# A change to a kernel

A Trainium2 kernel in Tile. Each change is traced through the code before it is run; then its result is given, and at the end why.

## The inputs

From the reference program:

~~~python
D_MODEL = 1024
BATCH = 1
SEQ = 256
DEPTH = 2
HEAD_DIM = 64
N_MOBA_HEADS = D_MODEL // (2 * HEAD_DIM)
N_DSA_HEADS = D_MODEL // (2 * HEAD_DIM)
MOBA_WIDTH = N_MOBA_HEADS * HEAD_DIM
DSA_WIDTH = N_DSA_HEADS * HEAD_DIM
MIX_WIDTH = MOBA_WIDTH + DSA_WIDTH
ROPE_THETA = 500000.0
ROPE_DIM = HEAD_DIM // 4
MOBA_BLOCK = 256
MOBA_TOPK = 3
MOBA_Q_CHUNK = 32
N_IDX_HEADS = 8
IDX_DIM = 64
DSA_TOPK = 256
DSA_Q_CHUNK = 64
D_FF = 2816
CONV_WIDTH = 3
NORM_EPS = 1e-6
N_MOD = 6
PROJ_WIDTH = 3 * MOBA_WIDTH + 3 * DSA_WIDTH + N_IDX_HEADS * IDX_DIM + IDX_DIM + N_IDX_HEADS
kernel_name = "moba_dsa_hymba_hybrid_block"
_drawn_inputs = setup_inputs
def setup_inputs(seed: int = 0) -> dict:
    key = jax.random.key(seed)
    ks = jax.random.split(key, 20)
    f32 = jnp.float32
    nrm = lambda k, shape, s: jax.random.normal(k, shape, f32) * s
    return {
        "x": nrm(ks[0], (BATCH, SEQ, D_MODEL), 1.0),
        "c": nrm(ks[1], (BATCH, D_MODEL), 1.0),
        "w_ada": nrm(ks[2], (DEPTH, D_MODEL, N_MOD * D_MODEL), 0.5 * D_MODEL ** -0.5),
        "b_ada": nrm(ks[3], (DEPTH, N_MOD * D_MODEL), 0.02),
        "g_pre_mix": 1.0 + nrm(ks[4], (DEPTH, D_MODEL), 0.02),
        "w_in": nrm(ks[5], (DEPTH, D_MODEL, PROJ_WIDTH), D_MODEL ** -0.5),
        "g_moba_out": 1.0 + nrm(ks[6], (DEPTH, MOBA_WIDTH), 0.1),
        "g_dsa_out": 1.0 + nrm(ks[7], (DEPTH, DSA_WIDTH), 0.1),
        "w_out": nrm(ks[8], (DEPTH, MIX_WIDTH, D_MODEL), MIX_WIDTH ** -0.5),
        "g_post_mix": 1.0 + nrm(ks[9], (DEPTH, D_MODEL), 0.02),
        "g_pre_ffn": 1.0 + nrm(ks[10], (DEPTH, D_MODEL), 0.02),
        "w_up_act": nrm(ks[11], (DEPTH, D_MODEL, D_FF), D_MODEL ** -0.5),
        "w_up_lin": nrm(ks[12], (DEPTH, D_MODEL, D_FF), D_MODEL ** -0.5),
        "w_conv": nrm(ks[13], (DEPTH, CONV_WIDTH, D_FF), CONV_WIDTH ** -0.5),
        "b_conv": nrm(ks[14], (DEPTH, D_FF), 0.02),
        "w_down": nrm(ks[15], (DEPTH, D_FF, D_MODEL), D_FF ** -0.5),
        "g_post_ffn": 1.0 + nrm(ks[16], (DEPTH, D_MODEL), 0.02),
    }
def setup_inputs(seed=0):
    import zlib
    import numpy as np
    out = dict(_drawn_inputs(seed))
    spreads = {}
    factors = {'g_post_mix': 5.087, 'g_pre_ffn': 4.181, 'b_conv': 5.425, 'g_post_ffn': 15.418}
    for name, (base, spread) in spreads.items():
        noise = np.random.default_rng([zlib.crc32(name.encode()), seed]).standard_normal(out[name].shape)
        drawn = base * np.exp(spread * noise) if base else spread * noise
        out[name] = __import__('jax').numpy.asarray(drawn.astype(out[name].dtype))
    for name, factor in factors.items():
        out[name] = (out[name] * factor).astype(out[name].dtype)
    return out
~~~

## The kernel

This version passes the check below.

~~~python
from contextlib import ExitStack
import numpy as np
import concourse.bass as bass
import concourse.tile as tile
from concourse import mybir
from concourse._compat import with_exitstack
from concourse.masks import make_identity
F32 = mybir.dt.float32
F32R = mybir.dt.float32r
BF = mybir.dt.bfloat16
AF = mybir.ActivationFunctionType
OP = mybir.AluOpType
AX = mybir.AxisListType
D = 1024
S = 256
DEPTH = 2
HD = 64
FF = 2816
NF = FF // 128
EPS = 1e-6
TOPK = 64
NEG = -1.0e30
FILL = -1.0e38
MARK = -3.0e38
_QI, _KI = 3072, 3584
CHUNKS = [
    ("ia", list(range(_QI, _QI + 256)) + list(range(_KI, _KI + 36))),
    ("ib", list(range(_QI + 256, _QI + 512)) + list(range(_KI + 36, _KI + 72))),
] + [(n, list(range(512 * i, 512 * i + 512))) for i, n in enumerate(("mq", "mk", "mv", "dq", "dk", "dv"))]
CCOLS = dict(CHUNKS)
STREAM = DEPTH * (6 * D * D + D * 3656 + D * D + 3 * D * FF)
class Background:
    def __init__(self):
        self.chains = {}
    def add(self, chain, gen):
        self.chains.setdefault(chain, []).append([gen, 0])
    def tick(self):
        for c in list(self.chains.values()):
            if c:
                c[0][1] -= 1
                self._advance(c)
    def _advance(self, c):
        while c and c[0][1] <= 0:
            try:
                c[0][1] = next(c[0][0]) or 1
            except StopIteration:
                c.pop(0)
    def run(self, main):
        for _ in main:
            self.tick()
    def drain(self, *names):
        while any(self.chains.get(n) for n in names):
            self.tick()
@with_exitstack
def trunk(ctx: ExitStack, tc, plan, x, c, stream, small, rope, out):
    nc = tc.nc
    pool = lambda name, **k: ctx.enter_context(tc.tile_pool(name=name, **k))
    con = pool("con", bufs=1)
    wrk = pool("wrk", bufs=2)
    wts = pool("wts", bufs=4)
    ps = pool("ps", bufs=1, space=bass.MemoryType.PSUM)
    bg = Background()
    def bank(i):
        return ps.tile([128, 512], F32, name=f"b{i}", tag=f"b{i}")
    tps = {"free": [6, 7], "n": 0}
    def tp_bank():
        tps["n"] += 1
        return bank(tps["free"][tps["n"] % len(tps["free"])])
    def t2(dt=F32):
        return wrk.tile([128, 512], dt, name="t2", tag="t2", bufs=11)
    def big(name, dt=F32):
        return wrk.tile([128, 4, S], dt, name=name, tag="big", bufs=7)
    def tiny(n):
        return wrk.tile([128, n], F32, name=f"tiny{n}", tag=f"tiny{n}", bufs=8)
    st = {"off": 0, "behind": ()}
    def load(*units):
        n = sum(u[3] for u in units)
        t = wts.tile([128, 2048], F32, name="raw", tag="raw", bufs=6)
        nc.sync.dma_start(t[:, :n], bass.AP(tensor=stream.tensor, offset=stream.offset + st["off"],
                                            ap=[[n, 128], [1, n]]))
        st["off"] += 128 * n
        plan.append(units)
        r, o = [], 0
        for u in units:
            r.append(t[:, o:o + u[3]])
            o += u[3]
        return r
    def split(raw, where=None):
        n = raw.shape[-1]
        if where is None:
            hi = wts.tile([128, 1024], F32R, name="wh", tag="wh", bufs=5)
            lo = wts.tile([128, 1024], F32R, name="wl", tag="wl", bufs=5)
        else:
            hi = big("dh", F32R).rearrange("p a b -> p (a b)")
            lo = big("dl", F32R).rearrange("p a b -> p (a b)")
        with ExitStack() as behind:
            for ins in st["behind"]:
                behind.enter_context(tc.issue_after(ins))
            nc.scalar.activation(out=hi[:, :n], in_=raw, func=AF.Copy)
            nc.vector.tensor_tensor(out=lo[:, :n], in0=raw, in1=hi[:, :n].bitcast(F32), op=OP.subtract)
        return hi, lo
    xt = con.tile([128, 2, D], F32, name="xt")
    ct = con.tile([128, 8], F32, name="ct")
    smt = con.tile([128, DEPTH, 176], F32, name="smt")
    rt = con.tile([128, 2, 4, 16], F32, name="rt")
    nc.scalar.dma_start(ct, c.rearrange("b (p k) -> p (b k)", p=128))
    ident = con.tile([128, 128], F32, name="ident")
    make_identity(nc, ident)
    cs = con.tile([128, 8], F32, name="cs")
    nc.scalar.activation(out=cs, in_=ct, func=AF.Silu)
    cs32 = con.tile([128, 8, 32], F32, name="cs32")
    nc.vector.tensor_copy(cs32, cs[:, :, None].to_broadcast([128, 8, 32]))
    negi = con.tile([128, 128], BF, name="negi")
    nc.vector.tensor_scalar(out=negi, in0=ident, scalar1=NEG, scalar2=None, op0=OP.mult)
    late = con.tile([128, 256], F32, name="late")
    nc.gpsimd.memset(late, 0.0)
    nc.gpsimd.affine_select(out=late[:, 128:], in_=late[:, 128:], pattern=[[-1, 128]],
                            compare_op=OP.is_ge, fill=1.0, base=0, channel_multiplier=1)
    lateb = con.tile([128, 128], BF, name="lateb")
    nc.vector.tensor_copy(lateb, late[:, 128:])
    fill = con.tile([128, 256], F32, name="fill")
    nc.vector.tensor_scalar(out=fill, in0=late, scalar1=FILL, scalar2=None, op0=OP.mult)
    mhalf = con.tile([128, 1], F32, name="mhalf")
    nc.gpsimd.memset(mhalf, -0.5)
    mods = [con.tile([128, 48], F32, name=f"mod{l}") for l in range(DEPTH)]
    def scol(l, name):
        o = {"b_ada": 0, "g_pre_mix": 48, "g_pre_ffn": 56, "g_post_mix": 64, "g_post_ffn": 72,
             "g_moba": 80, "g_dsa": 84, "w0": 88, "w1": 110, "w2": 132, "bc": 154}[name]
        return smt[:, l, o:]
    def gemv(l, chunks, b, gap, first=0):
        nch = len(chunks)
        nk = 4 // nch
        p = bank(b)
        for i in range(8 // nk):
            r = load(("a", l, (chunks, i * nk, nk), 2048))[0]
            for k in range(nk):
                kt = i * nk + k
                for j in range(nch):
                    g = k * nch + j
                    nc.tensor.matmul(p[32 * g:32 * g + 32, :], lhsT=cs32[:, kt, :],
                                     rhs=r[:, 512 * g:512 * g + 512], start=i == 0, stop=i == 8 // nk - 1)
            if i >= first:
                yield gap
        e = t2()
        nc.scalar.activation(out=e, in_=p, func=AF.Copy)
        yield 2
        q = bank(b)
        for j in range(4):
            nc.tensor.transpose(q[:, 128 * j:128 * j + 128], e[:, 128 * j:128 * j + 128], ident)
        qv = q.rearrange("p (a g r) -> p g a r", a=4, g=4)[:, :, :, 0]
        m = mods[l][:, 4 * chunks[0]:4 * (chunks[-1] + 1)].rearrange("p (g a) -> p g a", a=4)
        bv = scol(l, "b_ada")[:, 4 * chunks[0]:4 * (chunks[-1] + 1)].rearrange("p (g a) -> p g a", a=4)
        nc.vector.tensor_tensor(out=m, in0=qv[:, :nch], in1=bv, op=OP.add)
        for k in range(1, nk):
            nc.vector.tensor_tensor(out=m, in0=qv[:, k * nch:(k + 1) * nch], in1=m, op=OP.add)
    def gemv_v(l, j0, j1, gap):
        for j in range(j0, j1, 2):
            r = load(("v_a", l, j, 2048))[0]
            for i in range(2):
                ri = r[:, 1024 * i:1024 * i + 1024]
                nc.vector.scalar_tensor_tensor(out=ri, in0=ri, scalar=1.0, in1=crow, op0=OP.mult, op1=OP.mult,
                                               accum_out=mods[l][:, j + i:j + i + 1])
                yield gap
        nc.vector.tensor_tensor(out=mods[l][:, j0:j1], in0=mods[l][:, j0:j1],
                                in1=scol(l, "b_ada")[:, j0:j1], op=OP.add)
    def pre_scale(l, which):
        a = wrk.tile([128, 8], F32, name="prescale", tag="prescale", bufs=2)
        o = 8 if which == "mix" else 32
        nc.vector.scalar_tensor_tensor(out=a, in0=mods[l][:, o:o + 8], scalar=1.0,
                                       in1=scol(l, "g_pre_" + which)[:, :8], op0=OP.add, op1=OP.mult)
        return a, mods[l][:, o - 8:o]
    def gate_rows(l, which):
        o = 16 if which == "mix" else 40
        gc = wrk.tile([128, 8], F32, name="gatecol", tag="gatecol", bufs=2)
        nc.vector.tensor_tensor(out=gc, in0=mods[l][:, o:o + 8],
                                in1=scol(l, "g_post_" + which)[:, :8], op=OP.mult)
        g = wrk.tile([128, D], F32, name="gate", tag="gate", bufs=1)
        spread(g, gc)
        return g
    def spread(rows, cols):
        for b in range(2):
            p = tp_bank()
            for j in range(4):
                k = 4 * b + j
                nc.tensor.transpose(p[:, 128 * j:128 * j + 128],
                                    cols[:, k:k + 1].to_broadcast([128, 128]), ident)
            nc.scalar.activation(out=rows[:, 512 * b:512 * b + 512], in_=p, func=AF.Copy)
    def rstd(parts, n):
        s = tiny(2)
        for i, a in enumerate(parts):
            junk = t2(BF)
            nc.scalar.activation(out=junk, in_=a, func=AF.Square, scale=float(n) ** -0.5,
                                 accum_out=s[:, i:i + 1])
        r = tiny(1)
        if len(parts) == 1:
            nc.gpsimd.tensor_scalar(out=r, in0=s[:, 0:1], scalar1=EPS, scalar2=None, op0=OP.add)
        else:
            nc.gpsimd.tensor_scalar(out=r, in0=s[:, 0:1], scalar1=s[:, 1:2], scalar2=EPS, op0=OP.add, op1=OP.add)
        r2 = tiny(1)
        nc.gpsimd.tensor_tensor(out=r2, in0=r, in1=mhalf, op=OP.pow)
        return r2
    def hT_tiles():
        return (wrk.tile([128, 8, S], F32R, name="hh", tag="hh", bufs=2),
                wrk.tile([128, 8, S], F32R, name="hl", tag="hl", bufs=2))
    def turn4(x, b):
        p = bank(b)
        for j in range(4):
            nc.tensor.transpose(p[:, 128 * j:128 * j + 128], x[:, 128 * j:128 * j + 128], ident)
        return p
    def to_T(p, t, k0, scale, bias, hh, hl, on_act=False):
        f = t2()
        for j in range(4):
            pj, fj = p[:, 128 * j:128 * j + 128], f[:, 128 * j:128 * j + 128]
            if on_act:
                a = nc.scalar.activation(out=fj, in_=pj, func=AF.Identity, scale=scale[:, j:j + 1],
                                     bias=bias[:, j:j + 1])
            elif bias is None:
                nc.vector.tensor_scalar(out=fj, in0=pj, scalar1=scale[:, j:j + 1], scalar2=None, op0=OP.mult)
            else:
                nc.vector.tensor_scalar(out=fj, in0=pj, scalar1=scale[:, j:j + 1],
                                        scalar2=bias[:, j:j + 1], op0=OP.mult, op1=OP.add)
        ks = slice(k0, k0 + 4)
        tt = slice(128 * t, 128 * t + 128)
        fv = f.rearrange("p (k t) -> p k t", k=4)
        if on_act:
            nc.vector.tensor_copy(hh[:, ks, tt], fv)
        else:
            a = nc.scalar.activation(out=hh[:, ks, tt], in_=fv, func=AF.Copy)
        d = nc.vector.tensor_tensor(out=hl[:, ks, tt], in0=fv, in1=hh[:, ks, tt].bitcast(F32), op=OP.subtract)
        return a.ins, d.ins
    def stat(t):
        return rstd([xt[:, t, :512], xt[:, t, 512:]], D)
    def norm_T(t, r, banks):
        xn = [t2(), t2()]
        for h in range(2):
            nc.vector.tensor_scalar(out=xn[h], in0=xt[:, t, 512 * h:512 * h + 512], scalar1=r, scalar2=None,
                                    op0=OP.mult)
        return [turn4(xn[h], banks[h]) for h in range(2)]
    def mod_T(p, t, scale, bias, hh, hl):
        i = [to_T(p[h], t, 4 * h, scale[:, 4 * h:], bias[:, 4 * h:], hh, hl, on_act=h == 1) for h in (1, 0)]
        return i[1][0], i[1][1]
    def residual(t, y, g):
        r = rstd(y, D)
        d = [t2(), t2()]
        for h in range(2):
            nc.vector.tensor_tensor(out=d[h], in0=y[h], in1=g[:, 512 * h:512 * h + 512], op=OP.mult)
        yield
        for h in range(2):
            xh = xt[:, t, 512 * h:512 * h + 512]
            nc.vector.scalar_tensor_tensor(out=xh, in0=d[h], scalar=r, in1=xh, op0=OP.mult, op1=OP.add)
        yield
    def boundary(ys, g, scale, bias, hh, hl, filler):
        r0, r1 = residual(0, ys[0], g), residual(1, ys[1], g)
        next(r0)
        next(r0)
        next(r1)
        s0 = stat(0)
        next(r1)
        p0 = norm_T(0, s0, (4, 5))
        filler()
        s1 = stat(1)
        mod_T(p0, 0, scale, bias, hh, hl)
        p1 = norm_T(1, s1, (6, 4))
        return mod_T(p1, 1, scale, bias, hh, hl)
    def rope_out(p, dst, t, is_q, nh):
        i = 0 if is_q else 2
        nc.scalar.activation(out=dst[:, :, 16:], in_=p[:, :, 16:], func=AF.Copy, scale=0.125 if is_q else 1.0)
        a = wrk.tile([128, 8, 16], F32, name="ra", tag="ra", bufs=2)[:, :nh]
        b = wrk.tile([128, 8, 16], F32, name="rb", tag="rb", bufs=2)[:, :nh]
        cosv = rt[:, t, i, :][:, None, :].to_broadcast([128, nh, 16])
        sinv = rt[:, t, i + 1, :][:, None, :].to_broadcast([128, nh, 16])
        nc.vector.tensor_tensor(out=a, in0=p[:, :, :16], in1=cosv, op=OP.mult)
        nc.vector.tensor_tensor(out=b[:, :, :8], in0=p[:, :, 8:16], in1=sinv[:, :, :8], op=OP.mult)
        nc.vector.tensor_tensor(out=b[:, :, 8:], in0=p[:, :, :8], in1=sinv[:, :, 8:], op=OP.mult)
        nc.vector.tensor_tensor(out=dst[:, :, :16], in0=a, in1=b, op=OP.add)
    def heads_T(src, dst, t):
        yield 4
        p = tp_bank()
        for j in range(4):
            nc.tensor.transpose(p[:, 128 * j:128 * j + 128], src[:, 128 * j:128 * j + 128], ident)
        nc.vector.tensor_copy(dst[:, :, 128 * t:128 * t + 128], p.rearrange("p (j t) -> p j t", j=4))
    acc = {"n": 0}
    def project_units(l, name):
        n = len(CCOLS[name])
        per = 2 if n == 512 else 3
        u = [("w", l, (name, k, min(per, 8 - k)), min(per, 8 - k) * n) for k in range(0, 8, per)]
        return [u[i:i + 2] for i in range(0, len(u), 2)]
    def project(l, name, hh, hl, nbanks, done):
        n = len(CCOLS[name])
        w = []
        for us in project_units(l, name):
            for u, raw in zip(us, first.pop(0) if first else load(*us)):
                hi, lo = split(raw)
                w += [(hi[:, j * n:j * n + n], lo[:, j * n:j * n + n]) for j in range(u[2][2])]
        for t in range(2):
            tt = slice(128 * t, 128 * t + 128)
            a = bank(acc["n"] % nbanks)
            acc["n"] += 1
            for k in range(8):
                for i, (l_, r_) in enumerate(((hh, 0), (hl, 0), (hh, 1))):
                    nc.tensor.matmul(a[:, :n], lhsT=l_[:, k, tt], rhs=w[k][r_],
                                     start=k == 0 and i == 0, stop=k == 7 and i == 2)
                yield
            done(t, a[:, :n])
    def indexer(t, qiT, kiT, wi, res):
        nk = 128 * (t + 1)
        nh = 512 // nk
        sc = wrk.tile([128, 256], F32, name="iscore", tag="iscore", bufs=2)[:, :nk]
        first = True
        for b in range(4 // nh):
            pp = [bank(4), bank(5)]
            for j in range(nh):
                for par in range(2):
                    o = 64 * par
                    nc.tensor.matmul(pp[par][:, j * nk:j * nk + nk],
                                     lhsT=qiT[o:o + 64, b * nh + j, 128 * t:128 * t + 128],
                                     rhs=kiT[o:o + 64, :nk], start=True, stop=True)
            for par in range(2):
                r = t2()
                nc.scalar.activation(out=r, in_=pp[par], func=AF.Relu)
                for j in range(nh):
                    h = 2 * (b * nh + j) + par
                    nc.vector.scalar_tensor_tensor(out=sc, in0=r[:, j * nk:j * nk + nk], scalar=wi[:, h:h + 1],
                                                   in1=fill[:, 256 - nk:] if first else sc,
                                                   op0=OP.mult, op1=OP.add)
                    first = False
            yield 3
        m8 = tiny(8)
        for _ in range(TOPK // 8):
            nc.vector.max(out=m8, in_=sc)
            nc.vector.match_replace(out=sc, in_to_replace=m8, in_values=sc, imm_value=MARK)
            yield 1
        mask = wrk.tile([128, 256], BF, name="mask", tag="mask", bufs=2)[:, :nk]
        nc.vector.scalar_tensor_tensor(out=mask, in0=sc, scalar=-2.0e38, in1=late[:, 256 - nk:],
                                       op0=OP.is_gt, op1=OP.max)
        res[t] = mask
    def attend(qT, kT, v, masks, finish):
        sets = [(0, 0), (1, 0), (1, 1)]
        outs = {}
        live = {}
        def scores(i):
            t, b = sets[i]
            nk = 128 * (t + 1)
            nh = 512 // nk
            mask = masks[t] if masks is not None else None
            pp = [bank(4 + par).rearrange("p (h k) -> p h k", h=nh) for par in range(2)]
            for pv in pp:
                if mask is None:
                    nc.tensor.matmul(pv[:, :, nk - 128:], lhsT=negi,
                                     rhs=lateb[:, None, :].to_broadcast([128, nh, 128]),
                                     start=True, stop=False, skip_group_check=True)
                else:
                    nc.tensor.matmul(pv, lhsT=negi, rhs=mask[:, None, :].to_broadcast([128, nh, nk]),
                                     start=True, stop=False, skip_group_check=True)
            for j in range(nh):
                for par in range(2):
                    q = 64 * par
                    nc.tensor.matmul(pp[par][:, j, :], lhsT=qT[q:q + 64, b * nh + j, 128 * t:128 * t + 128],
                                     rhs=kT[q:q + 64, b * nh + j, :nk], start=False, stop=True,
                                     skip_group_check=True)
            for par in range(2):
                pv = pp[par]
                nm = tiny(4)[:, :nh]
                nc.vector.tensor_reduce(out=nm, in_=pv, axis=AX.X, op=OP.max, negate=True)
                e = t2()
                ev = e.rearrange("p (h k) -> p h k", h=nh)
                sm = tiny(4)[:, :nh]
                for j in range(nh):
                    nc.scalar.activation(out=ev[:, j, :], in_=pv[:, j, :], func=AF.Exp, bias=nm[:, j:j + 1],
                                         accum_out=sm[:, j:j + 1])
                rs = wrk.tile([128, 4], F32, name="rs", tag="rs", bufs=4)[:, :nh]
                nc.vector.reciprocal(out=rs, in_=sm)
                live[i, par] = [e, rs]
        def turn(i, par):
            e = live[i, par][0]
            tp = tp_bank()
            for j in range(4):
                nc.tensor.transpose(tp[:, 128 * j:128 * j + 128], e[:, 128 * j:128 * j + 128], ident)
            eT = t2()
            nc.scalar.activation(out=eT, in_=tp, func=AF.Copy)
            live[i, par][0] = eT
        def values(i, par):
            t, b = sets[i]
            nb = t + 1
            nh = 4 // nb
            eT, rs = live.pop((i, par))
            if t not in outs:
                outs[t] = wrk.tile([128, 512], F32, name="o", tag="o", bufs=3)
            o = outs[t].rearrange("p (j r d) -> p j r d", r=2, d=HD)[:, b * nh:b * nh + nh, par, :]
            po = tp_bank()
            for j in range(nh):
                h = 2 * (b * nh + j) + par
                for k in range(nb):
                    nc.tensor.matmul(po[:, 64 * j:64 * j + 64],
                                     lhsT=eT[:, 128 * (j * nb + k):128 * (j * nb + k) + 128],
                                     rhs=v[:, 2 * k:2 * k + 2, :].rearrange("p a b -> p (a b)")[:, 64 * h:64 * h + 64],
                                     start=k == 0, stop=k == nb - 1)
            nc.vector.tensor_tensor(out=o, in0=po[:, :64 * nh].rearrange("p (h d) -> p h d", d=HD),
                                    in1=rs[:, :, None].to_broadcast([128, nh, HD]), op=OP.mult)
        for i in range(len(sets)):
            scores(i)
            if i:
                values(i - 1, 0)
                values(i - 1, 1)
                if sets[i - 1][0] != sets[i][0]:
                    bg.add("out", finish(sets[i - 1][0], outs[sets[i - 1][0]]))
            yield 4
            turn(i, 0)
            yield 1
            turn(i, 1)
            yield 1
        values(len(sets) - 1, 0)
        values(len(sets) - 1, 1)
        bg.add("out", finish(1, outs[1]))
    def group_out(t, o, g, k0, hh, hl):
        r = rstd([o], 512)
        on = t2()
        nc.vector.tensor_scalar(out=on, in0=o, scalar1=r, scalar2=None, op0=OP.mult)
        yield 4
        tps["n"] += 1
        to_T(turn4(on, tps["free"][tps["n"] % len(tps["free"])]), t, k0, g, None, hh, hl)
    def mm3(y, hh, hl, wh, wl, first, last):
        nc.tensor.matmul(y, lhsT=hh, rhs=wh, start=first, stop=False)
        nc.tensor.matmul(y, lhsT=hl, rhs=wh, start=False, stop=False)
        nc.tensor.matmul(y, lhsT=hh, rhs=wl, start=False, stop=last)
    def ffn_load(l, i, raws):
        raws.extend(load(("u", l, i, 1024), ("v", l, i, 1024)))
        raws.extend(load(("d", l, i, 1024), ("u", l, i + 1, 1024)))
        raws.extend(load(("v", l, i + 1, 1024), ("d", l, i + 1, 1024)))
    def half(a, h):
        return a[:, 512 * h:512 * h + 512]
    nc.scalar.dma_start(smt, small)
    crow = con.tile([128, D], F32, name="crow")
    tps["free"] = [6]
    spread(crow, cs)
    tps["free"] = [6, 7]
    turned = None
    for i, _ in enumerate(gemv(0, (0, 1, 2, 3), 7, 1)):
        if i == 3:
            nc.sync.dma_start(xt[:, 0, :], x[0, :128, :])
            turned = norm_T(0, stat(0), (4, 5))
        if i == 7:
            first = [load(*u) for u in project_units(0, "ia")]
            nc.sync.dma_start(xt[:, 1, :], x[0, 128:, :])
            nc.sync.dma_start(rt, rope)
    hh, hl = hT_tiles()
    scale, bias = pre_scale(0, "mix")
    mod_T(turned, 0, scale, bias, hh, hl)
    mod_T(norm_T(1, stat(1), (6, 7)), 1, scale, bias, hh, hl)
    for l in range(DEPTH):
        qiT = big("qT")
        kiT = wrk.tile([128, S], F32, name="kiT", tag="kiT", bufs=1)
        qs, kis, wis = {}, {}, {}
        def idx_out(b, t, a):
            if b == 0:
                qs[t] = t2()
                kis[t] = wrk.tile([128, 128], F32, name="ki", tag="ki", bufs=2)
                wis[t] = wrk.tile([128, 8], F32, name="wi", tag="wi", bufs=2)
            q, ki = qs[t], kis[t]
            rope_out(a[:, :256].rearrange("p (h d) -> p h d", d=HD),
                     q[:, 256 * b:256 * b + 256].rearrange("p (h d) -> p h d", d=HD), t, True, 4)
            if b == 0:
                rope_out(a[:, None, 256:292], ki[:, None, :36], t, False, 1)
                return
            nc.scalar.activation(out=ki[:, 36:64], in_=a[:, 256:284], func=AF.Copy)
            nc.scalar.activation(out=wis[t], in_=a[:, 284:292], func=AF.Copy, scale=8.0 ** -0.5)
            nc.vector.tensor_copy(ki[:, 64:], ki[:, :64])
            bg.add("T", heads_T(q, qiT, t))
            bg.add("T", ki_T(ki, t))
        def ki_T(ki, t):
            p = tp_bank()
            nc.tensor.transpose(p[:, :128], ki, ident)
            nc.vector.tensor_copy(kiT[:, 128 * t:128 * t + 128], p[:, :128])
            yield 1
        def qk_done(dst, is_q):
            def f(t, a):
                r = t2()
                rope_out(a.rearrange("p (h d) -> p h d", d=HD), r.rearrange("p (h d) -> p h d", d=HD), t, is_q, 8)
                bg.add("T", heads_T(r, dst, t))
            return f
        def v_done(dst):
            def f(t, a):
                nc.scalar.activation(out=dst[:, 2 * t:2 * t + 2, :], in_=a.rearrange("p (a b) -> p a b", a=2),
                                     func=AF.Copy)
            return f
        def run_project(name, done):
            bg.run(project(l, name, hh, hl, 3, done))
        oh, ol = hT_tiles()
        run_project("ia", lambda t, a: idx_out(0, t, a))
        run_project("ib", lambda t, a: idx_out(1, t, a))
        if l == 0:
            bg.add("ada", gemv_v(l, 16, 32, 4))
        bg.add("ada", gemv(l, (8, 9), 3, 10))
        masks = {}
        mqT, mkT, mv = big("qT"), big("kT"), big("v")
        run_project("mq", qk_done(mqT, True))
        bg.drain("T")
        for t in range(2):
            bg.add("att", indexer(t, qiT, kiT, wis[t], masks))
        run_project("mk", qk_done(mkT, False))
        run_project("mv", v_done(mv))
        bg.drain("T")
        bg.add("att", attend(mqT, mkT, mv, None, lambda t, o: group_out(t, o, scol(l, "g_moba"), 0, oh, ol)))
        dqT, dkT, dv = big("qT"), big("kT"), big("v")
        run_project("dq", qk_done(dqT, True))
        run_project("dk", qk_done(dkT, False))
        run_project("dv", v_done(dv))
        bg.drain("T", "ada", "att", "out")
        gate = gate_rows(l, "mix")
        bg.add("att", attend(dqT, dkT, dv, masks, lambda t, o: group_out(t, o, scol(l, "g_dsa"), 4, oh, ol)))
        ys = [[bank(0), bank(1)], [bank(2), bank(3)]]
        wo = {}
        def out_rows(tiles, k0, k1, half_major):
            for k in range(k0, k1):
                if k not in wo:
                    for kk, raw in zip((k, k + 1), load(("o", l, k, 1024), ("o", l, k + 1, 1024))):
                        wo[kk] = split(raw)
                for t in tiles if half_major is False else ():
                    tt = slice(128 * t, 128 * t + 128)
                    for h in range(2):
                        mm3(ys[t][h], oh[:, k, tt], ol[:, k, tt], half(wo[k][0], h), half(wo[k][1], h),
                            k == 0, k == 7)
                        yield
            for t in tiles if half_major else ():
                tt = slice(128 * t, 128 * t + 128)
                for h in range(2):
                    for k in range(k0, k1):
                        mm3(ys[t][h], oh[:, k, tt], ol[:, k, tt], half(wo[k][0], h), half(wo[k][1], h),
                            k == 0, k == 7)
                        yield
        bg.run(out_rows((0, 1), 0, 4, False))
        bg.drain("att", "out")
        bg.run(out_rows((0, 1), 4, 6, None))
        raws = []
        ffn_load(l, 0, raws)
        ffn0 = [split(raws.pop(0), "ffn0") for _ in range(3)]
        bg.run(out_rows((0, 1), 4, 8, True))
        filler = gemv(l, (10, 11), 7, 30, first=3)
        tps["free"] = [6]
        hh, hl = hT_tiles()
        scale, bias = pre_scale(l, "ffn")
        def fill_in():
            bg.add("ada", filler)
            bg.tick()
        st["behind"] = boundary(ys, gate, scale, bias, hh, hl, fill_in)
        w0, w1, w2, bc = (scol(l, n) for n in ("w0", "w1", "w2", "bc"))
        ys = [[bank(0), bank(1)], [bank(2), bank(3)]]
        pend = []
        def up(i, res):
            p = bank(4 + (i + 1) % 2)
            if i % 2 == 0 and i:
                ffn_load(l, i, raws)
            if i > 2:
                st["behind"] = ()
            for s in range(2):
                hi, lo = split(raws.pop(0)) if i else ffn0[s]
                for k in range(8):
                    kk = slice(128 * k, 128 * k + 128)
                    mm3(p[:, 256 * s:256 * s + 256], hi[:, kk], lo[:, kk], hh[:, k, :], hl[:, k, :],
                        k == 0, k == 7)
                    if k % 2:
                        yield
            dh, dl = split(raws.pop(0), "d") if i else ffn0[2]
            ff = t2()
            z, av = ff[:, :S], ff[:, S:]
            ahl = t2(F32R)
            ah, al = ahl[:, :S], ahl[:, S:]
            nc.scalar.activation(out=z, in_=p[:, :256], func=AF.Identity, scale=w2[:, i:i + 1], bias=bc[:, i:i + 1])
            nc.vector.scalar_tensor_tensor(out=z[:, 1:], in0=p[:, :255], scalar=w1[:, i:i + 1], in1=z[:, 1:],
                                           op0=OP.mult, op1=OP.add)
            nc.vector.scalar_tensor_tensor(out=z[:, 2:], in0=p[:, :254], scalar=w0[:, i:i + 1], in1=z[:, 2:],
                                           op0=OP.mult, op1=OP.add)
            nc.scalar.activation(out=z, in_=z, func=AF.Gelu_apprx_tanh)
            nc.vector.tensor_tensor(out=av, in0=p[:, 256:], in1=z, op=OP.mult)
            nc.scalar.activation(out=ah, in_=av, func=AF.Copy)
            nc.vector.tensor_tensor(out=al, in0=av, in1=ah.bitcast(F32), op=OP.subtract)
            pend.append((i, ah, al, dh, dl))
        def down(items, tiles):
            for t in tiles:
                tt = slice(128 * t, 128 * t + 128)
                for h in range(2):
                    for i, ah, al, dh, dl in items:
                        mm3(ys[t][h], ah[:, tt], al[:, tt], half(dh, h), half(dl, h), i == 0, i == NF - 1)
                        yield
        for i in range(NF):
            if i == 4 and l + 1 < DEPTH:
                bg.add("ada", gemv_v(l + 1, 0, 32, 6))
            bg.run(up(i, None))
            if i < NF - 2 and len(pend) > 1:
                bg.run(down([pend.pop(0)], (0, 1)))
        bg.drain("ada")
        gate = gate_rows(l, "ffn")
        bg.run(down(pend, (0, 1)))
        tps["free"] = [6, 7]
        if l + 1 < DEPTH:
            hh, hl = hT_tiles()
            scale, bias = pre_scale(l + 1, "mix")
            boundary(ys, gate, scale, bias, hh, hl, lambda: None)
        else:
            for t in range(2):
                for i, _ in enumerate(residual(t, ys[t], gate)):
                    if i:
                        for h in range(2):
                            q = nc.sync if h == 0 else nc.scalar
                            q.dma_start(out[0, 128 * t:128 * t + 128, 512 * h:512 * h + 512],
                                        xt[:, t, 512 * h:512 * h + 512])
def _layout(a, plan):
    parts = []
    for units in plan:
        blocks = []
        for kind, l, key, n in units:
            if kind == "a":
                chunks, k0, k = key
                b = a["w_ada"][l].reshape(128, 8, 6 * D)[:, k0:k0 + k, 512 * chunks[0]:512 * (chunks[-1] + 1)]
            elif kind == "v_a":
                w = a["w_ada"][l][:, 128 * key:128 * key + 256].reshape(128, 8, 2, 128)
                b = w.transpose(3, 2, 1, 0)
            elif kind == "w":
                name, k0, k = key
                w = a["w_in"][l].reshape(8, 128, -1)[k0:k0 + k]
                b = w[:, :, CCOLS[name]].transpose(1, 0, 2)
            elif kind == "o":
                b = a["w_out"][l][128 * key:128 * key + 128]
            elif kind in "uv":
                w = a["w_up_act" if kind == "u" else "w_up_lin"][l].reshape(8, 128, FF)
                b = w[:, :, 128 * key:128 * key + 128].transpose(1, 0, 2)
            else:
                b = a["w_down"][l][128 * key:128 * key + 128]
            blocks.append(b.reshape(128, n))
        parts.append((blocks[0] if len(blocks) == 1 else np.concatenate(blocks, axis=1)).reshape(-1))
    stream = np.concatenate(parts)
    assert stream.size == STREAM
    return stream
def _small(a):
    def col(v):
        return v.reshape(DEPTH, -1, 128).transpose(2, 0, 1)
    return np.concatenate(
        [col(a[n]) for n in ("b_ada", "g_pre_mix", "g_pre_ffn", "g_post_mix", "g_post_ffn",
                             "g_moba_out", "g_dsa_out")]
        + [col(a["w_conv"][:, j]) for j in range(3)] + [col(a["b_conv"])], axis=2)
def _rope_table():
    f = np.float32
    pos = np.arange(S, dtype=f)
    inv = f(500000.0) ** (-np.arange(0, 16, 2, dtype=f) / f(16))
    ang = pos[:, None] * inv[None, :]
    co, si = np.cos(ang).astype(f), np.sin(ang).astype(f)
    cc, ss = np.concatenate([co, co], 1), np.concatenate([-si, si], 1)
    tab = np.stack([cc * f(0.125), ss * f(0.125), cc, ss], axis=1)
    return np.ascontiguousarray(tab.reshape(2, 128, 4, 16).transpose(1, 0, 2, 3))
def kernel(**inputs):
    import concourse.bacc as _bacc
    from concourse.bass_utils import run_bass_kernel_spmd as _run
    a = {k: np.ascontiguousarray(v) for k, v in inputs.items()}
    ins = {"x": a["x"], "c": a["c"], "stream": None, "small": _small(a), "rope": _rope_table()}
    nc = _bacc.Bacc("TRN2", target_bir_lowering=False, num_devices=1)
    arrays, args = {}, []
    for name, v in ins.items():
        if v is not None:
            v = arrays[f"in_{name}_dram"] = np.ascontiguousarray(v)
        shape = (STREAM,) if v is None else v.shape
        args.append(nc.dram_tensor(f"in_{name}_dram", shape, F32, kind="ExternalInput").ap())
    args.append(nc.dram_tensor("out_0_dram", (1, S, D), F32, kind="ExternalOutput").ap())
    plan = []
    with tile.TileContext(nc) as tc:
        trunk(tc, plan, *args)
    arrays["in_stream_dram"] = _layout(a, plan)
    r = _run(nc, [arrays], core_ids=[0])
    return r.results[0]["out_0_dram"]
~~~

## The check

Each version is built for the chip and then run in the instruction-level simulator with its race detector on. The run must end, and the outputs must be finite and agree with the reference within bounds. A version can fail by a data race, a semaphore race, a deadlock, NaN or inf, wrong values, a read of memory that it has not written, or a refusal by the build. The simulator fills memory that was never written with NaN and refuses most reads of bytes that still belong to an earlier tile. Tile gives a tile its slot at its first write; tiles of one tag take their slots in the order in which the code first writes them, while other ready work may be reordered; a deadlock over slots is found when the kernel is built.

## Change 1, to the kernel above

~~~diff
--- before.py
+++ after.py
@@ -27,7 +27,7 @@
     ("ia", list(range(_QI, _QI + 256)) + list(range(_KI, _KI + 36))),
     ("ib", list(range(_QI + 256, _QI + 512)) + list(range(_KI + 36, _KI + 72))),
 ] + [(n, list(range(512 * i, 512 * i + 512))) for i, n in enumerate(("mq", "mk", "mv", "dq", "dk", "dv"))]
-CCOLS = dict(CHUNKS)
+CCOLS = dict(CHUNKS, lin=list(range(512)))
 STREAM = DEPTH * (6 * D * D + D * 3656 + D * D + 3 * D * FF)
 class Background:
     def __init__(self):
@@ -278,19 +278,19 @@
         p = tp_bank()
         for j in range(4):
             nc.tensor.transpose(p[:, 128 * j:128 * j + 128], src[:, 128 * j:128 * j + 128], ident)
-        nc.vector.tensor_copy(dst[:, :, 128 * t:128 * t + 128], p.rearrange("p (j t) -> p j t", j=4))
+        nc.scalar.copy(dst[:, :, 128 * t:128 * t + 128], p.rearrange("p (j t) -> p j t", j=4))
     acc = {"n": 0}
     def project_units(l, name):
         n = len(CCOLS[name])
         per = 2 if n == 512 else 3
-        u = [("w", l, (name, k, min(per, 8 - k)), min(per, 8 - k) * n) for k in range(0, 8, per)]
+        u = [("b" if name == "lin" else "w", l, (name, k, min(per, 8 - k)), min(per, 8 - k) * n) for k in range(0, 8, per)]
         return [u[i:i + 2] for i in range(0, len(u), 2)]
-    def project(l, name, hh, hl, nbanks, done):
+    def project(l, name, hh, hl, nbanks, done, first=()):
         n = len(CCOLS[name])
         w = []
         for us in project_units(l, name):
             for u, raw in zip(us, first.pop(0) if first else load(*us)):
-                hi, lo = split(raw)
+                hi, lo = raw if isinstance(raw, tuple) else split(raw)
                 w += [(hi[:, j * n:j * n + n], lo[:, j * n:j * n + n]) for j in range(u[2][2])]
         for t in range(2):
             tt = slice(128 * t, 128 * t + 128)
@@ -424,6 +424,10 @@
         nc.tensor.matmul(y, lhsT=hl, rhs=wh, start=False, stop=False)
         nc.tensor.matmul(y, lhsT=hh, rhs=wl, start=False, stop=last)
     def ffn_load(l, i, raws):
+        if i < 4:
+            raws.extend(load(("u", l, i, 1024), ("d", l, i, 1024)))
+            raws.extend(load(("u", l, i + 1, 1024), ("d", l, i + 1, 1024)))
+            return
         raws.extend(load(("u", l, i, 1024), ("v", l, i, 1024)))
         raws.extend(load(("d", l, i, 1024), ("u", l, i + 1, 1024)))
         raws.extend(load(("v", l, i + 1, 1024), ("d", l, i + 1, 1024)))
@@ -483,10 +487,10 @@
                 nc.scalar.activation(out=dst[:, 2 * t:2 * t + 2, :], in_=a.rearrange("p (a b) -> p a b", a=2),
                                      func=AF.Copy)
             return f
-        def run_project(name, done):
-            bg.run(project(l, name, hh, hl, 3, done))
+        def run_project(name, done, first=()):
+            bg.run(project(l, name, hh, hl, 3, done, first))
         oh, ol = hT_tiles()
-        run_project("ia", lambda t, a: idx_out(0, t, a))
+        run_project("ia", lambda t, a: idx_out(0, t, a), first)
         run_project("ib", lambda t, a: idx_out(1, t, a))
         if l == 0:
             bg.add("ada", gemv_v(l, 16, 32, 4))
@@ -531,9 +535,9 @@
         bg.run(out_rows((0, 1), 0, 4, False))
         bg.drain("att", "out")
         bg.run(out_rows((0, 1), 4, 6, None))
+        first = [[split(raw, "lin" if g < 1 or u < 1 else None) for u, raw in enumerate(load(*us))]
+                 for g, us in enumerate(project_units(l, "lin"))]
         raws = []
-        ffn_load(l, 0, raws)
-        ffn0 = [split(raws.pop(0), "ffn0") for _ in range(3)]
         bg.run(out_rows((0, 1), 4, 8, True))
         filler = gemv(l, (10, 11), 7, 30, first=3)
         tps["free"] = [6]
@@ -546,21 +550,37 @@
         w0, w1, w2, bc = (scol(l, n) for n in ("w0", "w1", "w2", "bc"))
         ys = [[bank(0), bank(1)], [bank(2), bank(3)]]
         pend = []
+        lin = [wrk.tile([128, 512], F32, name="lin", tag="o", bufs=3).rearrange("p (j t) -> p j t", j=2)
+               for _ in range(2)]
+        def lin_T(r, t):
+            yield 3
+            p = turn4(r, 6)
+            for j in range(2):
+                nc.scalar.activation(out=lin[j][:, :, 128 * t:128 * t + 128],
+                                     in_=p[:, 256 * j:256 * j + 256].rearrange("p (j t) -> p j t", j=2),
+                                     func=AF.Copy)
+        def lin_done(t, a):
+            r = t2()
+            nc.scalar.activation(out=r, in_=a, func=AF.Copy)
+            bg.add("lin", lin_T(r, t))
+        acc["n"] = 0
+        bg.run(project(l, "lin", hh, hl, 2, lin_done, first))
         def up(i, res):
             p = bank(4 + (i + 1) % 2)
-            if i % 2 == 0 and i:
+            if i % 2 == 0:
                 ffn_load(l, i, raws)
             if i > 2:
                 st["behind"] = ()
-            for s in range(2):
-                hi, lo = split(raws.pop(0)) if i else ffn0[s]
+            for s in range(2 if i > 3 else 1):
+                hi, lo = split(raws.pop(0))
                 for k in range(8):
                     kk = slice(128 * k, 128 * k + 128)
                     mm3(p[:, 256 * s:256 * s + 256], hi[:, kk], lo[:, kk], hh[:, k, :], hl[:, k, :],
                         k == 0, k == 7)
                     if k % 2:
                         yield
-            dh, dl = split(raws.pop(0), "d") if i else ffn0[2]
+            bg.drain("lin")
+            dh, dl = split(raws.pop(0), "d")
             ff = t2()
             z, av = ff[:, :S], ff[:, S:]
             ahl = t2(F32R)
@@ -571,7 +591,7 @@
             nc.vector.scalar_tensor_tensor(out=z[:, 2:], in0=p[:, :254], scalar=w0[:, i:i + 1], in1=z[:, 2:],
                                            op0=OP.mult, op1=OP.add)
             nc.scalar.activation(out=z, in_=z, func=AF.Gelu_apprx_tanh)
-            nc.vector.tensor_tensor(out=av, in0=p[:, 256:], in1=z, op=OP.mult)
+            nc.vector.tensor_tensor(out=av, in0=p[:, 256:] if i > 3 else lin[i // 2][:, i % 2, :], in1=z, op=OP.mult)
             nc.scalar.activation(out=ah, in_=av, func=AF.Copy)
             nc.vector.tensor_tensor(out=al, in0=av, in1=ah.bitcast(F32), op=OP.subtract)
             pend.append((i, ah, al, dh, dl))
@@ -615,9 +635,9 @@
             elif kind == "v_a":
                 w = a["w_ada"][l][:, 128 * key:128 * key + 256].reshape(128, 8, 2, 128)
                 b = w.transpose(3, 2, 1, 0)
-            elif kind == "w":
+            elif kind in "wb":
                 name, k0, k = key
-                w = a["w_in"][l].reshape(8, 128, -1)[k0:k0 + k]
+                w = a["w_in" if kind == "w" else "w_up_lin"][l].reshape(8, 128, -1)[k0:k0 + k]
                 b = w[:, :, CCOLS[name]].transpose(1, 0, 2)
             elif kind == "o":
                 b = a["w_out"][l][128 * key:128 * key + 128]
~~~

### Trace

1. Hunks in order.
   - `CCOLS` gains `lin` (512 columns).
   - `heads_T` evacuates PSUM b6/b7 with `nc.scalar.copy`.
   - `project_units` tags `lin` units "b".
   - `project` takes `first` as a parameter and accepts ready (hi, lo) tuples.
   - `ffn_load` drops `v` for i < 4.
   - `run_project` passes `first` on.
   - `first` is refilled with `lin` splits (tags big, wh, wl), and `ffn0` goes.
   - New `lin` tiles use tag "o"; `lin_T` uses b6; `lin_done` uses t2; `project` for `lin` uses b0/b1.
   - `up` does one matmul set for i < 4, drains "lin", and reads `lin` instead of `p[:, 256:]`.
   - `_layout` handles kind "b".

2. Does the weight stream still total `STREAM`? For `lin`, n = 512 and per = 2, so there are units at k = 0, 2, 4, 6 of 1024 each, loaded in two pairs. That is 4096 per partition. The dropped `v` units are i = 0..3 at 1024, also 4096. `w_up_lin` columns 0..511 are exactly blocks 0..3. For i ≥ 4, loads at 4, 6, ..., 20 bring 18 `v` units. The sum is unchanged, so `assert stream.size == STREAM` holds.

3. Layout of kind "b": `reshape(8, 128, -1)[k0:k0 + k]` then `w[:, :, CCOLS[name]].transpose(1, 0, 2)` gives [128, 2, 512], reshaped to 1024. `project` slices `hi[:, j * n:j * n + n]` for j = 0, 1, matching row blocks k0 and k0+1. The earlier tests for "a" and "v_a" come first, and "b" is not in "uv". The plan is appended in load order, so moved loads stay matched.

4. `first` as a name: at l = 0, "ia" gets the preloaded list and pops it empty. "ib" and the others get `()`, which is falsy, so `load(*us)` runs. The FFN part binds a new list of two groups, and `project(l, "lin", ...)` pops both. At l = 1, "ia" is given that same list, now `[]`, so it loads afresh. No stale `lin` weights reach "ia".

5. Slots of big (7): `"lin" if g < 1 or u < 1` is true for (0,0), (0,1), (1,0), so six big tiles are taken. The removed `ffn0` also took six. The attention readers of qT/kT/v were issued by `bg.drain("att", "out")` before. `up(0)` then asks for dh and dl: one slot is free and the other waits for a `lin` tile whose last reader is a matmul of `project`, traced earlier and independent of `up`. No cycle arises.

6. Slots of wh and wl (5 each): could the fourth `lin` split starve the output rows? `out_rows((0, 1), 4, 6, None)` splits rows 4 and 5 without matmuls. Then (1,1) takes one, and rows 6 and 7 two more: 4, 5, lin, 6, 7 makes exactly five. Rows 0..3 were consumed by the earlier pass. Rows 4..7 finish in `out_rows((0, 1), 4, 8, True)` with no further split, so `up(0)`'s u split finds slots after that. The count fits exactly.

7. Raw slots (6): two `lin` loads are consumed by immediate splits. The load of rows 6, 7, then four loads of `filler`, consumed by matmuls, follow. `ffn_load(0)` and `ffn_load(2)` put two loads each. Pops run u0, d0, u1, d1, which is the order `up` wants: one pop in `range(1)`, then d.

8. PSUM b0/b1: `ys` for the FFN is made by `bank(0)`.. before `project` calls `bank(acc["n"] % 2)`. Does the older tile() call hold the bank? A slot is given at first write. The `project` tiles are written first, while `ys[0][0]` is first written in `down`, after `up(1)`. The old `ys`, read by `residual` in `boundary`, precedes both. `lin_done` reads `a` into r and frees it. Order b0: old ys, lin t=0, new ys; consistent.

9. b6 and b7: `norm_T(1, s1, (6, 4))` fills b6, and `mod_T` reads it before `project` consumes `hh`. `lin_T` then writes b6. `filler` holds b7 only, and `tps["free"] = [6]` keeps `tp_bank` off b7. The two `lin_T` generators sit in one chain, so t = 0's reads of b6 are traced before t = 1's transposes.

10. Is `lin` complete before it is read? For t = 0, `bg.add` follows eight yields; the next tick yields 3 and later ones run it during t = 1. For t = 1 it is added at the generator's end; `up(0)` ticks four times, then `bg.drain("lin")` exhausts the chain before `av`. The drain is called from the main generator, so no background generator is re-entered. Both halves of each `lin` tile are written before the first read.

11. Index mapping: `turn4` puts feature block j at columns 128j. `p[:, 256 * j:256 * j + 256]` gives blocks 2j and 2j+1 into `lin[j][:, 0/1, 128t:]`. The read `lin[i // 2][:, i % 2, :]` is block i, [128, 256] by tokens. For i = 3: lin[1], index 1, block 3. Shapes agree with z and av.

12. Tag "o" (3): the DSA `o` tiles have had their last readers traced in `group_out` by the drain. Two `lin` tiles of the same [128, 512] F32 live until i = 1 and i = 3; the next layer's `o` follows. There is no growth of space.

13. For i < 4, `p[:, 256:]` is neither written nor read. `p[:, :256]` starts with `k == 0`, and the convolution reads only its first half. No unwritten PSUM is touched.

14. `issue_after` now covers the u0 and d0 splits too. Its targets are the ScalarE and VectorE instructions of the last `mod_T`, which wait on nothing in `up`. At l = 1 the `lin` splits see `st["behind"] = ()`, set from i = 3. No backward edge results.

15. `heads_T`'s `nc.scalar.copy` reads PSUM fp32 and writes SBUF fp32. The Trainium skill's PSUM page lets ScalarE read PSUM at element alignment. Destination and view are both [128, 4, 128]. Tile tracks the changed engine, including against VectorE on that bank.

16. Numerics: `project` sums hh·hi, hl·hi and hh·lo, the same three products as `mm3`. The transposes carry fp32 against `ident`. Only the operand roles change.

17. No fault was found. The riskiest new access is the b0 write by `project` after `ys` is already named, closed by slot assignment at first write; next is the read of `lin` in `up(0)`, closed by `bg.drain("lin")`. The exact fit of wh/wl at five is the remaining slot risk. The forecast is a pass.

Verdict before the run: it passes the check (chance of passing: 89 in 100).

### Result

The version passed the check.

## Why change 1 passed

A near version read memory that it had not written, or went out of bounds:

~~~text
RuntimeError: Attempt to read data for sbuf tensor lin_1871 (id: 363) accessed memory that's potentially conflicting with
  - o_1077 (line 388, id: 206)
~~~

From that version to this one:

~~~diff
--- before.py
+++ after.py
@@ -554,5 +554,5 @@
                for _ in range(2)]
         def lin_T(r, t):
-            yield 4
+            yield 3
             p = turn4(r, 6)
             for j in range(2):
@@ -580,4 +580,5 @@
                     if k % 2:
                         yield
+            bg.drain("lin")
             dh, dl = split(raws.pop(0), "d")
             ff = t2()
~~~

The place that could break is the multiply in `up(0)`, which reads `lin[0][:, 0, :]`, all 256 tokens, while tokens 128..255 are written by the second `lin_T`. That generator is added when `project` ends, with no tick left. `up(0)` has four yields, hence four ticks, before the read.

In the near version the first tick stores the delay 4; the next three leave 3, 2 and 1, so the copies for t = 1 are traced after the multiply. The bytes belonged to an earlier `o` tile, since `lin` shares tag "o". The message names that pair: a read of `lin_1871` conflicting with `o_1077`. That the failing read is this multiply at i = 0 is likely; the message does not name the instruction.

With `yield 3` the ticks leave 3, 2, 1, 0, so the fourth finishes the transposes and copies. `bg.drain("lin")` then finds nothing to do here, but states the requirement regardless of the count. Either line alone suffices by this count (not run separately). The deciding rule comes from the code and the message: Tile orders a read only behind writes already traced, and the checker refuses most reads of bytes that still belong to an earlier tile.

On a chip. No chip run of this version is shown, and a pass in the simulator leaves that open.

The trace in hindsight. The forecast was right. Step 10 decided it: it located the second `lin_T` as added at the generator's end and required both halves before the read.

One wording there is false: "`bg.drain("lin")` exhausts the chain before `av`". The fourth tick has already counted 3 down to 0 and emptied the chain; the drain does nothing. Step 17 repeats this with "closed by `bg.drain("lin")`", where `yield 3` already closes it.

The pass settles the slot doubts of steps 5 to 8, including the five-tile fit of wh and wl. No step rested on left-out lines.

To carry over. When a kernel's background generator writes a tile that the main generator reads, count the ticks between adding it and the read, and check that a delay or a drain makes the write be traced first.
